# A change to a kernel

A Trainium2 kernel in raw Bass. Each change is traced through the code before it is run; then its result is given, and at the end why.

## The inputs

From the reference program:

~~~python
D_MODEL = 1024
BATCH = 1
SEQ = 512
DEPTH = 2
GRID_W = 64
CTX_LEN = 256
N_MIXERS = 2
N_SSD_LAYERS = (DEPTH + N_MIXERS - 1) // N_MIXERS
N_ATTN_LAYERS = DEPTH // N_MIXERS
EPS = 1e-6
SSD_EXPAND = 2
D_INNER = SSD_EXPAND * D_MODEL
SSD_HEADDIM = 64
SSD_HEADS = D_INNER // SSD_HEADDIM
SSD_GROUPS = 8
SSD_HPG = SSD_HEADS // SSD_GROUPS
D_STATE = 128
CONV_W = 5
SSD_CHUNK = 128
CONV_DIM = D_INNER + 2 * SSD_GROUPS * D_STATE
SSD_IN_DIM = 2 * D_INNER + 2 * SSD_GROUPS * D_STATE + 2 * SSD_HEADS
HEAD_DIM = 64
N_Q_HEADS = D_MODEL // HEAD_DIM
N_KV_HEADS = 4
Q_PER_KV = N_Q_HEADS // N_KV_HEADS
D_ATTN = N_Q_HEADS * HEAD_DIM
QKV_DIM = (N_Q_HEADS + 2 * N_KV_HEADS) * HEAD_DIM
ROPE_AXIS_DIM = HEAD_DIM // 2
ROPE_THETA = 10000.0
Q_BLOCK = 128
N_EXPERTS = 16
D_EXPERT = D_MODEL
EC_CAPACITY = 2
DEPTH_2 = 1
CHUNK = 64
N_MEM = 256
BRANCH_WIDTH = 512
N_BRANCH = 3
LRU_WIDTH = BRANCH_WIDTH
LRU_BLOCKS = 8
LRU_BLOCK = LRU_WIDTH // LRU_BLOCKS
CONV_WIDTH = 4
LRU_C = 8.0
def setup_inputs(seed=0):
    out = dict(first_inputs(seed))
    for name, value in second_inputs(seed + 1).items():
        if name != "x":
            out[name + "_2"] = value
    return out
def setup_inputs(seed=0):
    import zlib
    import numpy as np
    out = dict(_drawn_inputs(seed))
    spreads = {}
    factors = {'attn_q_norm_w': 8.0,
     'attn_k_norm_w': 8.0,
     'lru_b_a_2': 22.642,
     'lru_b_x_2': 8.0,
     'pool_scale_2': 4.909,
     'b_gate_2': 8.0,
     'g_mix_post_2': 3.454,
     'g_mem_pre_2': 4.44,
     'g_mem_kv_2': 2.959,
     'g_mem_post_2': 13.894,
     'g_ffn_pre_2': 11.422,
     'g_ffn_post_2': 22.021}
    for name, (base, spread) in spreads.items():
        noise = np.random.default_rng([zlib.crc32(name.encode()), seed]).standard_normal(out[name].shape)
        drawn = base * np.exp(spread * noise) if base else spread * noise
        out[name] = __import__('jax').numpy.asarray(drawn.astype(out[name].dtype))
    for name, factor in factors.items():
        out[name] = (out[name] * factor).astype(out[name].dtype)
    return out
~~~

## The kernel

This version passes the check below. Parts that the changes do not touch are left out, as marked.

~~~python
import itertools
from contextlib import ExitStack
import numpy as np
import concourse.bass as bass
from concourse import mybir
F32 = mybir.dt.float32
F32R = mybir.dt.float32r
BF16 = mybir.dt.bfloat16
ALU = mybir.AluOpType
ACT = mybir.ActivationFunctionType
AX = mybir.AxisListType
P = 128
D = 1024
KD = D // P
LAT, CTX = 512, 256
# ... lines 16 to 18 left out
EPS = 1e-6
HALF = 512
# ... lines 21 to 29 left out
PADW = LATP + CTX + 2 * PADL
# ... lines 31 to 36 left out
SLOTS = 3
# ... lines 38 to 42 left out
CUTS = 4
# ... lines 44 to 48 left out
class Ring:
# ... lines 50 to 53 left out
        self.done = env.marks
# ... lines 55 to 66 left out
        first, before = len(self.ends), self.marks
# ... lines 68 to 72 left out
        before, blocks_before, out = self.marks, self.blocks_p, []
        self.done_ahead, self.ahead = self.ahead, 0
        for blocks in chunks:
# ... lines 76 to 85 left out
    def cut_high(self, eng, blocks, views, m):
        k, ks, cols, _ = blocks[m]
        if m == 0 or blocks[m - 1][0] != k:
            self.wait(eng, k)
        if m >= CUTS:
            eng.wait_ge(self.done, blocks[m - CUTS][3])
        src, hi = views[k][:, ks, cols], self.part(self.hi, m, ks, cols)
        if eng is self.act:
            return eng.activation(hi, src, ACT.Copy)
        return eng.tensor_copy(hi, src)
    def cut_low(self, pool, blocks, views, m):
        k, ks, cols, _ = blocks[m]
        hi, lo = self.part(self.hi, m, ks, cols), self.part(self.lo, m, ks, cols)
        pool.tensor_tensor(lo, views[k][:, ks, cols], hi, ALU.subtract).then_inc(self.low_p, 1)
    def cut(self, pool, blocks, views):
        for m in range(len(blocks)):
# ... lines 102 to 111 stand in the diff
            self.cut_low(pool, [(k, ks, cols, 0)] * (m + 1), {k: src}, m)
        self.ahead = len(blocks)
    def cut_after(self, act, blocks, views, m, marks):
        while m < len(blocks) and (m < CUTS or blocks[m - CUTS][3] <= marks):
            self.cut_high(act, blocks, views, m).then_inc(self.high_s, 1)
            m += 1
        return m
    def cut_rest(self, pool, blocks, views):
        for m in range(self.done_ahead, len(blocks)):
            self.highs += 1
            pool.wait_ge(self.high_s, self.highs)
            self.cut_low(pool, blocks, views, m)
    def part(self, x, m, ks, cols):
# ... lines 125 to 137 left out
class Stream:
    def __init__(self, env, layer, slots, landed):
        self.ins, self.layer, self.slots, self.landed = env.ins, layer, slots, landed
# ... lines 141 to 143 left out
    def load_to(self, sp, end):
        for n in range(self.loaded, min(end, CHUNKS * E)):
            e, c = divmod(n, CHUNKS)
            name, part = (("moe_w1", "moe_w3")[c % 2], c // 2) if c < 4 else ("moe_w2", c - 4)
# ... lines 148 to 156 left out
        self.env = env
        self.at = base
    def __enter__(self):
        self.es = ExitStack()
        self.bank = self.env.sem_banks[self.env.stage % 2]
# ... lines 162 to 165 left out
    def sb(self, name, shape):
        size = int(np.prod(shape[1:]))
        self.at += size
        assert self.at <= AREA, (name, self.at)
        return carve(self.env, self.at - size, shape)
    def sbr(self, name, shape, dtype=F32R):
        self.at = -(-self.at // 8) * 8
        self.at += int(np.prod(shape[1:]))
        return carve_r(self.env, f"{name}_{self.env.stage}", self.at - int(np.prod(shape[1:])), shape, dtype)
    def sem(self, name):
        num = self.bank[self.n]
        self.n += 1
        return self.es.enter_context(self.env.nc.semaphore(f"{name}_{self.env.stage}", num))
# ... lines 179 to 182 left out
        def _(pool):
            pool.sem_clear(range(other[0], other[-1] + 1))
# ... lines 185 to 187 left out
def carve(env, at, shape):
    size = int(np.prod(shape[1:]))
    assert at + size <= AREA
    v = env.area[0:shape[0], at:at + size]
    if len(shape) == 3:
        v = v.rearrange("p (a b) -> p a b", a=shape[1])
    elif len(shape) == 4:
        v = v.rearrange("p (a b c) -> p a b c", a=shape[1], b=shape[2])
    return v
def carve_r(env, name, at, shape, dtype=F32R):
    size = int(np.prod(shape[1:]))
    assert at + size <= AREA and at % 8 == 0, (name, at, size)
    env.tiles += 1
    return env.nc.alloc_sbuf_tensor_at(f"{name}_{env.tiles}", shape, dtype, offset=env.area_at + 4 * at)[:]
# ... lines 202 to 213 left out
def setup(env):
    nc, ins = env.nc, env.ins
    with Stage(env, 0) as st:
# ... lines 217 to 222 left out
        at = 0
        for name, n in PARAM_ROWS:
            env.col_at[name] = at
            src = flat_rows(ins[name])
            done = 0
# ... lines 228 to 232 left out
        block = st.block()
        ps = env.ps
        @block.sync
        def _(sp):
            env.ring_.load_to(sp, 1)
            for i, s in enumerate(env.xin):
                sp.dma_start(env.x0[:, i, :], s).then_inc(env.x0_in, 16)
            env.ring_.load_to(sp, SLOTS)
# ... lines 241 to 266 left out
        def _(pe):
            pe.wait_ge(masks, 2)
            pe.wait_ge(loaded, 16 * (len(pieces) + 1))
            for t in range(tiles):
                pe.transpose(ps[:, t, 0:P], rows[:, t, :], env.ident[:]).then_inc(turned, 1)
        @block.vector
        def _(dve):
            for t in range(tiles):
                dve.wait_ge(turned, t + 1)
                dve.tensor_copy(env.cols[:, t * P:(t + 1) * P], ps[:, t, 0:P]).then_inc(copied, 1)
        @block.scalar
        def _(act):
            act.wait_ge(masks, 1)
            for src, t, r, k in pieces:
                act.dma_start(rows[r:r + k, t, :], src).then_inc(loaded, 16)
            act.dma_start(env.dtb[:], ins["ssd_dt_bias"].rearrange("a b c -> a (b c)")
                          .partition_broadcast(P)).then_inc(loaded, 16)
            act.wait_ge(loaded, 16 * (len(pieces) + 1))
            act.wait_ge(copied, 1)
            for v in range(2):
                act.activation(env.cond[:, :, v], env.cols[:, 8 * v:8 * v + 8], ACT.Silu)
def col(env, name, i=0):
    a = env.col_at[name] + i
    return env.cols[:, a:a + 1]
class Modulate:
    def __init__(self, env, st, chunks, banks, keep=()):
        self.env, self.chunks, self.banks, self.keep = env, chunks, banks, keep
        self.n = len(chunks)
        self.cond, self.pick = st.sb("padded_conditions", [P, KD, 32]), st.sb("pick_rows", [P, 2])
        self.part = st.sb("partial_rows", [P, HALF])
# ... lines 297 to 305 left out
    def place(self, i):
# ... lines 307 to 321 left out
        env, bank = self.env, self.banks[0]
# ... lines 323 to 333 left out
    def copy(self, act, i):
# ... lines 335 to 337 left out
        act.activation(self.part, self.env.ps[:, self.banks[0], :], ACT.Copy).then_inc(self.copied, 1)
    def sums(self, pe, i):
# ... lines 340 to 342 left out
        pe.matmul(self.env.ps[0:2, self.banks[1], :], self.pick, self.part, start=True, stop=True).then_inc(self.summed, 1)
# ... lines 344 to 356 left out
        env, (layer, c) = self.env, self.chunks[i]
# ... lines 358 to 368 left out
    def store(self, sp):
        for i, (layer, c) in enumerate(self.chunks):
            if c // 2 in self.keep:
                sp.wait_ge(self.added, i + 1)
                sp.dma_start(self.env.mod_dram[layer, :, c * HALF:(c + 1) * HALF], self.rows[:, self.place(i)]).then_inc(self.stored, 16)
    def kept(self, sp):
        sp.wait_ge(self.stored, 16 * sum(c // 2 in self.keep for _, c in self.chunks))
def prologue(env, base, hT):
    ps, ring = env.ps, env.ring_
# ... lines 378 to 380 left out
    with Stage(env, base) as st:
        mod = Modulate(env, st, [(0, c) for c in (0, 2, 1, 3)], (4, 5))
        whole = st.sb("features", [P, 4, HALF])
        junk = st.sb("squares", [P, D])
        ss, rstd = st.sb("mean_square", [P, NT]), st.sb("rstd", [P, NT])
# ... lines 386 to 388 left out
        at = [mod.end(i) for i in range(mod.n)]
        block = st.block()
        @block.sync
        def _(sp):
            mod.start(sp)
            ring.load_to(sp, len(ring.ends) + SLOTS)
        @block.gpsimd
        def _(pool):
            mod.prepare(pool)
            for n, (o, m, u, k) in enumerate(groups):
                pool.wait_ge(out, n + 1)
                pool.tensor_copy(hh[:, k, o:o + m], whole[:, n % 4, 0:m]).then_inc(high, 1)
# ... lines 401 to 430 left out
        def _(act):
            for i in range(NT):
                act.wait_ge(env.x0_in, 16 * NT)
                act.drain()
                act.activation(junk, x[:, i, :], ACT.Square, scale=float(D) ** -0.5, accum_out=ss[:, i:i + 1]).then_inc(squared, 1)
            act.wait_ge(eps_in, 1)
            act.activation(rstd, ss, ACT.Sqrt).then_inc(rooted, 1)
# ... lines 438 to 440 left out
            for i in range(NT):
                act.activation(x[:, i, :], x[:, i, :], ACT.Copy, scale=rstd[:, i:i + 1]).then_inc(scaled, 1)
            act.wait_ge(mod.filed, 2)
            for n, (o, m, u, k) in enumerate(groups):
# ... lines 445 to 451 left out
                act.activation(whole[:, n % 4, 0:m], ps[:, n % 4, 0:m], ACT.Identity, scale=mc(1, u, k), bias=mc(0, u, k)).then_inc(out, 1)
# ... lines 453 to 476 left out
def norm_turn(env, base, src, hT, groups, width=D, token_out=None, load=None, keep=None, ssd=False, ahead=(), first=None, tiled=False):
    parts = isinstance(hT, tuple)
    ps, ring = env.ps, env.ring_
    nt = sum(g[1] for g in groups)
    kd = width // P
    with Stage(env, base) as st:
# ... lines 483 to 485 left out
        else:
            squares = st.sb("squares", [P, width])
            junk = lambda i: squares
        ss = st.sb("mean_square", [P, nt])
# ... lines 490 to 503 left out
        block = st.block()
# ... lines 505 to 523 left out
        def _(pool):
            if ssd:
                pool.wait_ge(d_in, 16)
                for i in range(nt):
                    pool.wait_ge(xt_in[i % 2], 16 * (i // 2 + 1))
                    v = xb[:, i % 2, :].rearrange("p (h e) -> p h e", e=HD)
                    pool.tensor_tensor(v, v, dsk.unsqueeze(2).broadcast_to([P, H, HD]), ALU.mult).then_inc(dx, 1)
            if ahead:
                if tiled:
                    pool.wait_ge(scaled, nt)
                ring.cut_ahead(pool, ahead)
        @block.scalar
        def _(act):
            if first is not None:
                for i in range(nt + 1):
                    if i < nt:
                        act.drain()
                        act.activation(squares, src[:, i, :], ACT.Square, scale=float(width) ** -0.5,
                                       accum_out=ss1[:, i:i + 1]).then_inc(squared1, 1)
# ... lines 543 to 545 left out
            for i in range(nt + 2):
                if i < nt:
# ... lines 548 to 554 left out
                    act.activation(junk(i), src[:, t0 + i, :], ACT.Square, scale=float(width) ** -0.5,
                                   accum_out=ss[:, i:i + 1]).then_inc(squared, 1)
# ... lines 557 to 563 left out
            for gi, (_, m, sc, sh) in enumerate(groups):
                for k in range(kd):
# ... lines 566 to 569 left out
                    elif parts:
# ... lines 571 to 573 left out
                        act.activation(whole[:, n % 2, 0:m * P], ps[:, n % 8, 0:m * P], ACT.Identity,
                                       scale=sc(k), bias=sh(k) if sh else 0.0).then_inc(out[n % 2], 1)
                    elif k % 2 == 1:
                        act.wait_ge(turned, n + 1)
                        o = groups[gi][0] * P
                        act.activation(hT[:, k, o:o + m * P], ps[:, n % 8, 0:m * P], ACT.Identity,
                                       scale=sc(k), bias=sh(k) if sh else 0.0).then_inc(out[1], 1)
# ... lines 581 to 673 left out
def ssd_project(env, t, base):
    ps, ring, ins = env.ps, env.ring_, env.ins
    nz, nx = DI // HALF, (DI + 2 * G * NS) // HALF
    ft = nx * 4
    with Stage(env, base) as st:
# ... lines 679 to 698 left out
        first, at = len(ring.ends), []
        parts = [[(all_k, slice(0, 2 * H), 2)]] + [marked(HALF)] * nz + [[(all_k, slice(f * P, (f + 1) * P), 2) for f in range(4)]] * nx
        m0, b0, blocks = ring.marks, ring.blocks_p, []
# ... lines 702 to 705 left out
        load = lambda sp, n: ring.load_to(sp, first + 1 + 2 * n + SLOTS)
# ... lines 707 to 711 left out
        block = st.block()
# ... lines 713 to 815 left out
        def _(pool):
            mod.prepare(pool)
            ring.cut(pool, blocks, views)
# ... lines 819 to 857 left out
        def _(dve):
# ... lines 859 to 884 left out
            width = PADW - 4
# ... lines 886 to 906 left out
    ps = env.ps
# ... lines 908 to 953 left out
        block = st.block()
# ... lines 955 to 1192 left out
def project_add(env, base, X, hT, kd, gate=None, norm=None, load=None, out=None, ahead=None):
    ps, ring = env.ps, env.ring_
    nk = -(-kd // KD)
    with Stage(env, base) as st:
        spread = st.sb("row_weights", [P, D])
        o = st.sb("product", [P, NL, D])
        junk = st.sb("squares", [P, HALF])
        ss = st.sb("mean_squares", [P, 3, NL])
# ... lines 1201 to 1203 left out
        cuts, m0, b0 = ring.take_cut([[(slice(k, k + 2), slice(0, HALF), NL if c == nk - 1 and k + 2 == ks else 1)
# ... lines 1205 to 1209 left out
        block = st.block()
        @block.gpsimd
        def _(pool):
            ring.cut_rest(pool, cuts, views)
        @block.sync
        def _(sp):
            sp.dma_start(spread, (norm if gate is None else gate).partition_broadcast(P)).then_inc(row_in, 16)
            for i, s in load or ():
                sp.dma_start(X[:, i, :], s).then_inc(x_in, 16)
            ring.load_to(sp, len(ring.ends) + SLOTS)
            if ahead is not None:
                ahead(sp)
            if out is not None:
                for j in range(NL):
                    sp.wait_ge(summed, j + 1)
                    sp.dma_start(out[j * P:(j + 1) * P, :], X[:, j, :]).then_inc(stored, 16)
                sp.wait_ge(stored, 16 * NL)
        @block.tensor
        def _(pe):
            for m, (_, ks, cols, _) in enumerate(cuts):
                n, q = m // pairs, m % pairs
                pe.wait_ge(ring.low_p, b0 + m + 1)
                hi, lo = (ring.part(x, m, ks, cols) for x in (ring.hi, ring.lo))
                for j in range(NL):
                    for k in (2 * q, 2 * q + 1):
                        mm = products(pe, ps[:, 4 * n + j, :], tuple(x[:, k, j * P:(j + 1) * P] for x in hT),
                                      (hi[:, k % 2, :], lo[:, k % 2, :]), k == 0, k == kd - 1)
                    if q == pairs - 1 or j == NL - 1:
                        mm.then_inc(ring.done, 1)
# ... lines 1239 to 1298 left out
    ps, ring = env.ps, env.ring_
# ... lines 1300 to 1305 left out
        block = st.block()
        quad = lambda x, b: x[:, 4 * b:4 * b + 4, :].rearrange("p a b -> p (a b)")
        bank = lambda p, b: ps[:, 4 * (p % 2) + b, :]
        @block.sync
        def _(sp):
            for p, i in enumerate(order):
                if p >= 2:
                    sp.wait_ge(squared, p - 1)
                sp.dma_start(zb[:, p % 2, :], env.z_dram[i, :, :]).then_inc(zt_in[p % 2], 16)
            ring.load_to(sp, len(ring.ends) + SLOTS)
# ... lines 1316 to 1333 left out
        def _(act):
            for p, i in enumerate(order):
                act.wait_ge(gated, p + 1)
                act.drain()
                act.activation(zb[:, p % 2, :], y[:, i, :], ACT.Square, scale=float(DI) ** -0.5,
                               accum_out=rstd[:, i:i + 1]).then_inc(squared, 1)
                for b in range(4):
                    act.wait_ge(turned, 4 * p + b + 1)
                    act.activation(quad(parts[i][0], b), bank(p, b), ACT.Copy).then_inc(high, 1)
            act.wait_ge(eps_in, 1)
            act.activation(rstd, rstd, ACT.Sqrt).then_inc(rooted, 1)
        @block.tensor
        def _(pe):
            for p, i in enumerate(order):
                pe.wait_ge(gated, p + 1)
                for b in range(4):
                    if p >= 2:
                        pe.wait_ge(low, 4 * (p - 2) + b + 1)
                    for k in range(4):
                        a = (4 * b + k) * P
                        tr = pe.transpose(bank(p, b)[:, k * P:(k + 1) * P], y[:, i, a:a + P], env.ident[:])
                    tr.then_inc(turned, 1)
def ssd_out(env, base, X, rstd, parts, gates, load):
    ps, ring = env.ps, env.ring_
# ... lines 1358 to 1363 left out
        cuts, m0, b0 = ring.take_cut([[(slice(k, k + 2), slice(0, HALF), NT if c == 1 and k == KD - 2 else 1)
                                       for k in range(0, KD, 2)] for _ in range(2) for c in range(2)])
        views = {cuts[0][0] + n: ring.view(cuts[0][0] + n, KD, HALF) for n in range(4)}
        gain = lambda m, q: col(env, "ssd_norm_w", 2 * (m % pairs) + q)
        h0 = ring.highs
        ring.highs += len(cuts)
        block = st.block()
        @block.sync
        def _(sp):
            for u, r in enumerate(gates):
                sp.dma_start(rows[:, u, :], r.partition_broadcast(P)).then_inc(rows_in, 16)
            for i, src in load:
                sp.dma_start(X[:, i, :], src).then_inc(x_in, 16)
            ring.load_to(sp, len(ring.ends) + SLOTS)
        @block.tensor
        def _(pe):
            for m, (_, ks, cols, _) in enumerate(cuts):
                n, q = m // pairs, m % pairs
                pe.wait_ge(ring.low_p, b0 + m + 1)
                hi, lo = (ring.part(x, m, ks, cols) for x in (ring.hi, ring.lo))
                for i in range(NT):
                    if n == 1 and q == 0:
                        pe.wait_ge(out, i + 1)
                    for k in (2 * q, 2 * q + 1):
                        mm = products(pe, ps[:, i, :], tuple(x[:, k, :] for x in parts[i]), (hi[:, k % 2, :], lo[:, k % 2, :]),
                                      k == 0, k == kd - 1)
                    if q == pairs - 1 or i == NT - 1:
                        mm.then_inc(ring.done, 1)
        @block.scalar
        def _(act):
            for m, (k, ks, cols, _) in enumerate(cuts):
                if m == 0 or cuts[m - 1][0] != k:
                    ring.wait(act, k)
                if m >= CUTS:
                    act.wait_ge(ring.done, cuts[m - CUTS][3])
                hi = ring.part(ring.hi, m, ks, cols)
                for q in range(2):
                    mm = act.activation(hi[:, q, :], views[k][:, ks.start + q, :], ACT.Copy, scale=gain(m, q))
                mm.then_inc(ring.high_s, 1)
# ... lines 1403 to 1429 left out
    ps = env.ps
# ... lines 1431 to 1436 left out
        junk = st.sb("squares", [P, D])
        ss, rstd = st.sb("mean_square", [P, nt]), st.sb("rstd", [P, nt])
# ... lines 1439 to 1459 left out
        block = st.block()
        parts = [(0, 6, 0, NL)] + ([(1, 0, 0, NC)] if nt > NL else [])
        @block.sync
        def _(sp):
            sp.dma_start(rw, env.ins["moe_router_w"][layer].rearrange("(k p) e -> p k e", p=P)).then_inc(w_in, 16)
            if nt > NL:
                sp.dma_start(env.sum_dram[layer][0:nt * P, :].rearrange("(t p) d -> p t d", p=P), X[:, 0:nt, :]).then_inc(kept, 16)
            start(sp)
            sp.wait_ge(stored, 16 * nt)
            if nt > NL:
                sp.wait_ge(kept, 16)
        @block.gpsimd
        def _(pool):
            pool.memset(rws, 0.0).then_inc(padded, 1)
            pool.memset(aff, -1.0).then_inc(cleared, 1)
# ... lines 1475 to 1630 left out
def experts_columns(env, layer, X, nt, stream):
    ps, ring = env.ps, env.ring_
    L, R = PICK
    ctx = nt > NL
    segs = [(0, L)] + ([(L, R)] if ctx else [])
    S = sum(m for _, m in segs)
# ... lines 1637 to 1651 left out
        used, read = st.sem("inputs_used"), st.sem("outputs_used")
# ... lines 1653 to 1657 left out
        block = st.block()
# ... lines 1659 to 1833 left out
def experts_combined(env, layer, X, stream):
    ps, ring = env.ps, env.ring_
    L = PICK[0]
    with Stage(env, NL * D) as st:
# ... lines 1838 to 1845 left out
        used, read = st.sem("inputs_used"), st.sem("outputs_used")
# ... lines 1847 to 1850 left out
        block = st.block()
# ... lines 1852 to 1874 left out
        def _(pool):
            for e in range(E):
                if e >= 2:
                    pool.wait_ge(turned, e - 1)
                where = bass.IndirectOffsetOnAxis(ap=env.picks[0:L, e:e + 1], axis=0)
                pool.indirect_dma_start(out=rows_in[e % 2], out_offset=None, in_=env.xn_dram[layer],
                                        in_offset=where).then_inc(gathered[e % 2], 16)
                if e == 1:
                    pool.iota(tokens_, pattern=[[1, LAT]], base=0, channel_multiplier=0,
                              allow_small_or_imprecise_dtypes=True).then_inc(numbered, 1)
# ... lines 1885 to 1948 left out
        def _(act):
            def gathered_out(e):
                act.wait_ge(turned, e + 1)
                for k in range(KD):
                    last = act.activation(xg[:, k * L:(k + 1) * L], ps[:, T + k // 4, k % 4 * L:(k % 4 + 1) * L], ACT.Identity,
                                          scale=env.modc[:, 3, 0, k:k + 1], bias=env.modc[:, 2, 0, k:k + 1])
# ... lines 1955 to 1996 left out
    ring = [env.ring[:, (env.moe_at[layer] + c) % SLOTS, :] for c in range(SLOTS)]
# ... lines 1998 to 2012 left out
def project(env, base, jobs, mix=None):
    ps, ring = env.ps, env.ring_
    with Stage(env, base) as st:
        left = st.sem("sums_copied")
        closes = lambda kd, ks: ks.stop == kd
        cuts, m0, b0 = ring.take_cut([[(ks, cols, len(groups) if closes(kd, ks) else 1) for ks, cols, groups in blocks]
# ... lines 2019 to 2025 left out
        block = st.block()
        @block.sync
        def _(sp):
            ring.load_to(sp, len(ring.ends) + SLOTS)
            if mix is not None:
                sp.wait_ge(zeroed, 1)
                for m, name in enumerate(("lru_w_a_2", "lru_w_x_2")):
                    for b in range(2):
                        src = env.ins[name][0].rearrange("(c b) i j -> b i c j", b=2)[b]
                        dst = mix.wg[b * 64:(b + 1) * 64, m, :].rearrange("p (c j) -> p c j", c=4)[:, :, b * 64:(b + 1) * 64]
                        sp.dma_start(dst, src).then_inc(w_in, 16)
                sp.wait_ge(w_in, 64)
        @block.gpsimd
        def _(pool):
            ring.cut_rest(pool, cuts, views)
# ... lines 2041 to 2120 left out
ALL_K = slice(0, KD)
# ... lines 2122 to 2133 left out
    ps = env.ps
# ... lines 2135 to 2142 left out
        block = st.block()
        tiles = lambda n: n % NL + 1
        keys = lambda n: tiles(n) * P
        both = lambda n: ps[:, 2 * (n % 2):2 * (n % 2) + 2, 0:keys(n)]
        rows = [slice(r * HD, (r + 1) * HD) for r in range(2)]
        @block.sync
        def _(sp):
            env.ring_.load_to(sp, len(env.ring_.ends) + SLOTS)
# ... lines 2151 to 2238 left out
    ps = env.ps
# ... lines 2240 to 2247 left out
        block = st.block()
# ... lines 2249 to 2253 left out
        def _(sp):
            env.ring_.load_to(sp, len(env.ring_.ends) + SLOTS)
        @block.gpsimd
        def _(pool):
            env.ring_.cut_ahead(pool, [(slice(k, k + 2), slice(0, HALF)) for k in range(0, 4, 2)])
# ... lines 2259 to 2352 left out
    ps = env.ps
# ... lines 2354 to 2364 left out
        block = st.block()
# ... lines 2366 to 2374 left out
        def _(sp):
            env.ring_.load_to(sp, len(env.ring_.ends) + SLOTS)
        @block.gpsimd
        def _(pool):
            env.ring_.cut_ahead(pool, [(slice(k, k + 2), slice(0, HALF)) for k in range(0, 8, 2)])
# ... lines 2380 to 2499 left out
def project_qkv(env, base, q, kv, h, qT, kT):
    ps, ins, ring = env.ps, env.ins, env.ring_
# ... lines 2502 to 2504 left out
    with Stage(env, base) as st:
        sq = st.sb("squares", [P, 4 * HALF])
        ss = st.sb("head_rms", [P, 3, 32])
# ... lines 2508 to 2515 left out
        cuts, m0, b0, marks, ahead = [], ring.marks, ring.blocks_p, [], ring.ahead
# ... lines 2517 to 2523 left out
        block = st.block()
# ... lines 2525 to 2540 left out
        def _(sp):
            sp.dma_start(wq, ins["attn_q_norm_w"][0].partition_broadcast(P)).then_inc(w_in, 16)
            sp.dma_start(wk, ins["attn_k_norm_w"][0].partition_broadcast(P)).then_inc(w_in, 16)
            sp.dma_start(cos, ins["rope_cos"].rearrange("(t p) c -> p t c", p=P)).then_inc(w_in, 16)
            sp.dma_start(sin, ins["rope_sin"].rearrange("(t p) c -> p t c", p=P)).then_inc(w_in, 16)
            mod.start(sp)
            ring.load_to(sp, len(ring.ends) + SLOTS)
            mod.store(sp)
            mod.kept(sp)
        @block.gpsimd
        def _(pool):
            for m in range(ahead, len(cuts)):
                if m == CUTS:
                    mod.prepare(pool)
                ring.highs += 1
                pool.wait_ge(ring.high_s, ring.highs)
                ring.cut_low(pool, cuts, views, m)
# ... lines 2558 to 2617 left out
        def _(act):
            def root(j):
                act.wait_ge(eps_in, j + 1)
                act.activation(ss[:, j, 0:ns[j]], ss[:, j, 0:ns[j]], ACT.Sqrt).then_inc(rooted, 1)
            n_ = ring.cut_after(act, cuts, views, ahead, m0)
            marks = m0
            for j, (dst, a, nt) in enumerate(jobs):
# ... lines 2625 to 2631 left out
                for t in range(nt):
                    marks += 1
                    act.wait_ge(ring.done, marks)
                    act.activation(dst[:, t, a:a + HALF], ps[:, (g0[j] + t) % 6, :], ACT.Copy).then_inc(left, 1)
# ... lines 2636 to 2650 left out
        def _(dve):
# ... lines 2652 to 2656 left out
            def scale(j, x, nt, nh, wait):
# ... lines 2658 to 2665 left out
                dve.tensor_scalar(r, r, 1.0 / HD, EPS, ALU.mult, ALU.add).then_inc(eps_in, 1)
# ... lines 2667 to 2722 left out
class Gates:
    def __init__(self, env, st, h, chunks, banks, bufs, gs=None):
        ring = env.ring_
        self.env, self.h, self.chunks, self.banks, self.bufs = env, h, chunks, banks, bufs
# ... lines 2727 to 2730 left out
        self.cuts, self.m0, self.b0 = ring.take_cut([[(ALL_K, tile(f), 1) for f in range(4)] for _ in chunks])
# ... lines 2732 to 2735 left out
        ring = self.env.ring_
# ... lines 2737 to 2739 left out
    def products(self, pe, u):
        ring = self.env.ring_
# ... lines 2742 to 2748 left out
        mm.then_inc(ring.done, 1)
    def sigmoid(self, act, u):
        dg, n = self.chunks[u // 4] // 3, self.chunks[u // 4] % 3
        act.wait_ge(self.env.ring_.done, self.m0 + u + 1)
        if u >= self.bufs:
            act.wait_ge(self.stored[u % self.bufs], 16 * (u // self.bufs))
        act.activation(self.gs[:, u % self.bufs, :], self.env.ps[:, self.banks[u % 2], :], ACT.Sigmoid,
                       bias=col(self.env, "b_gate_2", n * KD + dg * 4 + u % 4)).then_inc(self.ready, 1)
        self.highs(act, u + 1)
    def store(self, sp):
        ring = self.env.ring_
# ... lines 2760 to 2768 left out
def recurrence(env, base, wg, ua, softplus, gate, yT, h, chunks, vT, v, wi):
    ps, ins = env.ps, env.ins
    with Stage(env, base) as st:
# ... lines 2772 to 2774 left out
        sums, sig, th, done = st.sem("gate_sums"), st.sem("sigmoids"), st.sem("tanh_sqrt"), st.sem("tile_done")
        gates = Gates(env, st, h, chunks, (4, 5), 1, gs=env.tri[:].rearrange("p a b -> p (a b)").unsqueeze(1))
        turned = st.sem("values_turned")
        block = st.block()
        @block.sync
        def _(sp):
            gates.store(sp)
        @block.gpsimd
        def _(pool):
            for u in range(gates.n):
                gates.low(pool, u)
# ... lines 2786 to 2804 left out
        def _(act):
            gates.highs(act, 0)
            for pair in ((0, 1), (2, 3)):
                for c in pair:
                    act.wait_ge(sums, c + 1)
                    if c >= 2:
                        act.wait_ge(done, c - 1)
# ... lines 2812 to 2826 left out
        def _(dve):
            for c in range(4):
# ... lines 2829 to 2840 left out
                dve.tensor_tensor(u, u, q, ALU.mult).then_inc(done, 1)
# ... lines 2842 to 2845 left out
def index_masks(env, base, qi, ki, wi, mask, pooled, yT, r, h, chunks):
    ps = env.ps
    heads, chunk, top_k = 8, 64, 128
    with Stage(env, base) as st:
        both = st.sb("scores_and_left_to_pick", [P, 2, 2, LAT])
# ... lines 2851 to 2855 left out
        logit, relu, used = st.sem("logits"), st.sem("relu_done"), st.sem("relu_used")
        gates = Gates(env, st, h, chunks, (4, 5), 2)
        block = st.block()
        order = [(t, h) for t in range(NL) for h in range(heads)]
        @block.sync
        def _(sp):
            sp.dma_start(wp, env.ins["w_pool_2"][0].rearrange("g c d -> c g d")).then_inc(w_in, 16)
            gates.store(sp)
# ... lines 2864 to 2882 left out
        def _(pool):
            for u in range(gates.n):
                gates.low(pool, u)
        @block.scalar
        def _(act):
            def relus(a, b):
                for n in range(a, b):
                    t = n // heads
                    act.wait_ge(logit, n + 1)
                    if n >= 4:
                        act.wait_ge(used, n - 3)
                    act.activation(r[:, n % 4, 0:(t + 1) * P], ps[:, n % 4, 0:(t + 1) * P], ACT.Relu, scale=64 ** -0.5).then_inc(relu, 1)
# ... lines 2895 to 2904 left out
        def _(dve):
            dve.tensor_scalar(w8, wi, heads ** -0.5, None, ALU.mult)
            n = 0
            for t in range(NL):
# ... lines 2909 to 2911 left out
                for h in range(heads):
                    dve.wait_ge(relu, n + 1)
                    if h == 0:
                        dve.tensor_scalar(s, r[:, n % 4, 0:keys], w8[:, t, h:h + 1], None, ALU.mult).then_inc(used, 1)
                    else:
                        dve.scalar_tensor_tensor(s, r[:, n % 4, 0:keys], w8[:, t, h:h + 1], s, ALU.mult, ALU.add).then_inc(used, 1)
# ... lines 2918 to 2921 left out
                if t == 0:
                    dve.tensor_scalar(mask[:, t, 0:keys], s, NEG / 2, -1e30, ALU.is_lt, ALU.mult)
                    continue
                a = s
                for k in range(top_k // 8):
                    b = work[:, k % 2, 0:keys]
                    dve.max(top, a)
                    dve.drain()
                    dve.match_replace(b, top, a, NEG)
                    dve.drain()
                    a = b
# ... lines 2933 to 2965 stand in the diff
                        mm = pe.matmul(ps[:, 4 * (c % 2) + f, :], w[:, k, tile(f)], branches[n][:, k, :], start=k == 0, stop=k == 3)
# ... lines 2967 to 2974 stand in the diff
                    m = acc[:, f, :]
                    dst = m if n == 0 else tmp[:, f % 2, :]
                    if n == 0:
                        dve.drain()
                    dve.tensor_tensor(dst, gs[:, c % 2, f, :], ps[:, 4 * (c % 2) + f, :], ALU.mult).then_inc(used, 1)
                    if n > 0:
                        dve.drain()
                        dve.tensor_tensor(m, m, tmp[:, f % 2, :], ALU.add)
                    if n == 2:
                        hi, lo = (x[:, dg * 4 + f, :] for x in merged)
                        dve.drain()
# ... lines 2986 to 2988 left out
def ffn_hidden(env, base, h, a):
    ps, ring = env.ps, env.ring_
    tiles = FF // P
    sizes = [min(4, tiles - 4 * c) for c in range(-(-tiles // 4))]
    with Stage(env, base) as st:
        sg = st.sb("silu_gate", [P, 4, LAT])
        whole = st.sbr("hidden", [P, 2, LAT], F32)
        act_s, used = st.sem("silu_done"), st.sem("ups_used")
        cuts, m0, b0 = ring.take_cut([[(ALL_K, tile(f), 1) for f in range(m)] for m in sizes for _ in range(2)])
        views = {cuts[0][0] + n: ring.view(cuts[0][0] + n, KD, sizes[n // 2] * P) for n in range(2 * len(sizes))}
        block = st.block()
        @block.sync
        def _(sp):
            ring.load_to(sp, len(ring.ends) + SLOTS)
        @block.tensor
        def _(pe):
            for c, m in enumerate(sizes):
                for part in range(2):
                    for f in range(m):
                        if c >= 1:
                            pe.wait_ge(*((act_s, 4 * (c - 1) + f + 1) if part == 0 else (used, 4 * (c - 1) + f + 1)))
                        n = 8 * c + part * m + f
                        pe.wait_ge(ring.low_p, b0 + n + 1)
                        hi, lo = (ring.part(x, n, ALL_K, tile(f)) for x in (ring.hi, ring.lo))
                        for k in range(KD):
                            mm = products(pe, ps[:, 4 * part + f, :], (hi[:, k, :], lo[:, k, :]), tuple(x[:, k, :] for x in h),
                                          k == 0, k == KD - 1)
                        mm.then_inc(ring.done, 1)
# ... lines 3017 to 3022 stand in the diff
            for c, m in enumerate(sizes):
                for f in range(m):
                    act.wait_ge(ring.done, m0 + 8 * c + f + 1)
                    if c >= 1:
                        act.wait_ge(used, 4 * (c - 1) + f + 1)
                    act.activation(sg[:, f, :], ps[:, f, :], ACT.Silu).then_inc(act_s, 1)
                    n = ring.cut_after(act, cuts, views, n, m0 + 8 * c + f + 1)
                for f in range(m):
                    n = ring.cut_after(act, cuts, views, n, m0 + 8 * c + m + f + 1)
        @block.vector
        def _(dve):
            for c, m in enumerate(sizes):
                for f in range(m):
                    dve.wait_ge(ring.done, m0 + 8 * c + m + f + 1)
                    dve.wait_ge(act_s, 4 * c + f + 1)
                    w, hi, lo = whole[:, f % 2, :], a[0][:, 4 * c + f, :], a[1][:, 4 * c + f, :]
                    dve.tensor_tensor(w, sg[:, f, :], ps[:, 4 + f, :], ALU.mult).then_inc(used, 1)
                    dve.drain()
                    dve.tensor_copy(hi, w)
                    dve.drain()
                    dve.tensor_tensor(lo, w, hi, ALU.subtract)
def build(nc, ins, out):
    env = Env()
    env.nc, env.ins, env.out, env.stage, env.col_at = nc, ins, out, 0, {}
    def dram(name, shape):
        return nc.dram_tensor(name, shape, F32).ap()
    env.mod_dram = dram("mod_rows_dram", (2, 2, 6 * D))
    env.gate_dram = dram("gate_dram", (24, P, LAT))
    env.rows_dram = dram("rows_dram", (NL, P, D))
    env.xn_dram = [dram(f"normed_rows{i}", (n, D)) for i, n in enumerate((TOK, LAT))]
    env.sum_dram = [dram(f"summed_rows{i}", (n, D)) for i, n in enumerate((TOK, LAT))]
    env.z_dram = dram("z_dram", (NT, P, DI))
    env.x_dram = dram("x_dram", (NT, P, DI))
    env.b_dram = dram("b_dram", (NT, P, G * NS))
    env.bt_dram = dram("bt_dram", (P, G, TOK))
    env.ct_dram = dram("ct_dram", (P, G, TOK))
    def kview(w, cols):
        return w[:, cols].rearrange("(k p) n -> p k n", p=P)
    with ExitStack() as es:
        sb = lambda name, shape: es.enter_context(nc.sbuf_tensor(name, shape, F32))
        env.tiles, env.area_at = 0, -(-nc.sbuf_base // 32) * 32
        env.area = sb("area", [P, AREA])
        env.ring = sb("ring", [P, SLOTS, SLOT])
        env.parts_at = -(-nc.sbuf_base // 32) * 32
        env.parts = sb("weight_parts", [P, 2, CUTS * CUT])
        env.hi = nc.alloc_sbuf_tensor_at("weights_high", [P, CUTS, CUT], F32R, offset=env.parts_at)
        env.lo = nc.alloc_sbuf_tensor_at("weights_low", [P, CUTS, CUT], F32R, offset=env.parts_at + 4 * CUTS * CUT)
        env.cols = sb("param_columns", [P, 3 * P])
        env.ident, env.ones, env.iota = sb("identity", [P, P]), sb("ones", [P, P]), sb("iota", [P, 16])
        env.picks = es.enter_context(nc.sbuf_tensor("picked_rows", [PICKS, E], mybir.dt.uint32))
        env.gates, env.gates_c = sb("picked_gates", [P, E]), sb("picked_context_gates", [2 * PICK[1], E])
        env.tokens = sb("picked_tokens", [P, E])
        env.spots = es.enter_context(nc.sbuf_tensor("picked_half_rows", [P, E], mybir.dt.uint32))
        env.spots_c = es.enter_context(nc.sbuf_tensor("picked_context_half_rows", [2 * PICK[1], E], mybir.dt.uint32))
        env.ident_b = es.enter_context(nc.sbuf_tensor("identity_bf16", [P, P], BF16))
        env.mask_b = es.enter_context(nc.sbuf_tensor("order_mask", [P, 2, P], BF16))
        env.tri = sb("triangles", [P, 4, P])
# ... lines 3080 to 3083 left out
        env.marks = es.enter_context(nc.semaphore("matmul_marks"))
# ... lines 3085 to 3179 left out
        NLD = NL * D
# ... lines 3181 to 3183 left out
        spent = at = 3 * NLD
        part, place = {}, {}
# ... lines 3186 to 3208 left out
        jobs.append((KD, 2 * HD, [twice(part["k"], HD, vT[HD:P, :])]))
        jobs.append(wide("qi", 0))
        jobs.append((KD, HD + 8, [twice(part["ki"], 8, vT[0:8, :])]))
        mix = Env()
        mix.wg, mix.ua = carve(env, place["yb"], [P, 2, 4 * P]), carve(env, place["yb"] + 8 * P, [P, 4, LAT])
        mix.lx, mix.pool, mix.softplus = part["lx"], part["pool"], carve(env, AREA - LAT - 8, [P, 4])
        scratch = place["yb"] + 8 * P + 4 * LAT
        project(env, scratch, jobs, mix)
        recurrence(env, scratch, mix.wg, mix.ua, mix.softplus, part["gate"], part["ya"], hp, (0, 1), vT, part["v"], part["wi"])
        mask = carve_r(env, "mask", spent, [P, NL, LAT], BF16)
        index_masks(env, place["yc"], part["qi"], part["ki"], part["wi"], mask, part["pool"], part["yb"], part["gate"], hp,
# ... lines 3220 to 3233 stand in the diff
        oT = tuple(carve_r(env, "outputs_parts", at + (8 + 4 * n) * LAT, [P, 4, LAT]) for n in range(2))
        at += 16 * LAT
        ms = slice(0, NM * P)
        project(env, at, [(KD, HALF, [features(hp, tile(f), all_, copy_to(qT[:, f, :])) for f in range(4)]),
                          (KD, HALF, [features(mh, tile(f), ms, copy_to(kT[:, f, :])) for f in range(4)]),
                          (KD, HALF, tokens(mh, half, [(t_, copy_to(v[:, t_, :])) for t_ in range(NM)]))])
        heads = [(qT[:, h, :], kT[:, h, :], [v[:, m, h * P:(h + 1) * P] for m in range(NM)], tuple(x[:, h, :] for x in oT)) for h in range(4)]
        attend_heads(env, at, heads, NM * P, P ** -0.5, P)
        project_add(env, at, X, oT, 4, norm=ins["g_mem_post_2"][0])
        norm_turn(env, 3 * NLD, X, hp, [(0, NL, lambda k: col(env, "g_ffn_pre_2", k), None)], keep=env.rows_dram,
# ... lines 3244 to 3246 left out
        project_add(env, NLD, X, ah, FF // P, norm=ins["g_ffn_post_2"][0],
                    load=[(i, env.rows_dram[i, :, :]) for i in range(NL)], out=out[0])
# ... lines 3249 to 3277 left out
~~~

## The check

Each version is built for the chip and then run in the instruction-level simulator with its race detector on. The run must end, and the outputs must be finite and agree with the reference within bounds. A version can fail by a data race, a semaphore race, a deadlock, NaN or inf, wrong values, a read of memory that it has not written, or a refusal by the build. The simulator fills memory that was never written with NaN and refuses most reads of bytes that still belong to an earlier tile. The race detector takes semaphore waits and drains, with what follows from them, as order. Queue order serves between TensorE's matmuls and transposes, except in the row-tile case below; on another engine it does not order a compute instruction's write after an earlier compute instruction's read, whatever the distance. It also counts as data races, when nothing orders them, two engines on one PSUM bank and 32-partition quadrant, reads included; two matmuls from different row tiles of one tiling mode into one bank and quadrant; and two Pool instructions in which different Q7 cores both read or both write the same 16 partitions, the cores being counted from each operand's start partition. A wait on an engine's compute instruction covers its earlier compute instructions. Most reads of SBUF or PSUM bytes last written under another tensor's name are refused, padding included.

## Change 1, to the kernel above

~~~diff
--- before.py
+++ after.py
@@ -102,10 +102,12 @@
             self.cut_high(pool, blocks, views, m)
             pool.drain()
             self.cut_low(pool, blocks, views, m)
-    def cut_ahead(self, pool, blocks):
+    def cut_ahead(self, pool, blocks, spent=None):
         k = len(self.ends)
         self.wait(pool, k)
         for m, (ks, cols) in enumerate(blocks):
+            if spent is not None:
+                pool.wait_ge(self.done, spent[m - CUTS][3])
             src = self.view(k, self.plan[k].shape[1], self.plan[k].shape[2])
             pool.tensor_copy(self.part(self.hi, m, ks, cols), src[:, ks, cols])
             pool.drain()
@@ -2933,33 +2935,70 @@
                 dve.tensor_tensor(mask[:, t, 0:keys], a, s, ALU.is_ge)
                 dve.drain()
                 dve.tensor_scalar(mask[:, t, 0:keys], mask[:, t, 0:keys], -1e30, None, ALU.mult)
-def merge(env, base, branches, acc, merged):
+def merge(env, base, branches, acc, merged, memory):
     ps, ring = env.ps, env.ring_
     with Stage(env, base) as st:
         gs = st.sb("gates", [P, 2, 4, LAT])
         tmp = st.sb("gated", [P, 2, LAT])
         used = st.sem("ups_used")
         gates_in = [st.sem("even_gates_in"), st.sem("odd_gates_in")]
+        mem, mem_parts, squares, mem_src = memory
+        nm, width = len(mem_src), len(mem_src) * P
+        ss = st.sb("memory_mean_square", [P, nm])
+        mem_in, mem_squared, mem_eps, mem_rooted = st.sem("memory_in"), st.sem("memory_squared"), st.sem("memory_eps_in"), st.sem("memory_rooted")
+        mem_inverse, mem_scaled, mem_turned = st.sem("memory_rstd"), st.sem("memory_scaled"), st.sem("memory_turned")
+        mem_high, mem_low = st.sem("memory_high_parts"), st.sem("memory_low_parts")
         first, m0 = ring.take([4] * 6)
         block = st.block()
+        mem_at = lambda k: ps[:, 6 + k // 2 % 2, k % 2 * width:(k % 2 + 1) * width]
+        gain = lambda k: col(env, "g_mem_kv_2", k)
         @block.sync
         def _(sp):
             for c in range(6):
                 if c >= 2:
                     sp.wait_ge(used, 4 * (c - 1))
                 sp.dma_start(gs[:, c % 2, :, :], env.gate_dram[4 * c:4 * c + 4, :, :].rearrange("f p t -> p f t")).then_inc(gates_in[c % 2], 16)
+                if c == 0:
+                    for i, src in enumerate(mem_src):
+                        sp.dma_start(mem[:, i, :], src).then_inc(mem_in, 16)
                 ring.load_to(sp, first + c + SLOTS)
             ring.load_to(sp, len(ring.ends) + SLOTS)
         @block.gpsimd
         def _(pool):
             env.ring_.cut_ahead(pool, [(slice(k, k + 2), slice(0, HALF)) for k in range(0, 8, 2)])
+        @block.scalar
+        def _(act):
+            act.wait_ge(mem_in, 16 * nm)
+            for i in range(nm):
+                act.drain()
+                act.activation(squares, mem[:, i, :], ACT.Square, scale=float(D) ** -0.5, accum_out=ss[:, i:i + 1]).then_inc(mem_squared, 1)
+            act.wait_ge(mem_eps, 1)
+            act.activation(ss, ss, ACT.Sqrt).then_inc(mem_rooted, 1)
+            act.wait_ge(mem_inverse, 1)
+            for i in range(nm):
+                act.activation(mem[:, i, :], mem[:, i, :], ACT.Copy, scale=ss[:, i:i + 1]).then_inc(mem_scaled, 1)
+            for k in range(KD):
+                act.wait_ge(mem_turned, k // 4 + 1)
+                act.activation(mem_parts[0][:, k, :], mem_at(k), ACT.Copy, scale=gain(k)).then_inc(mem_high, 1)
         @block.tensor
         def _(pe):
+            def turn_memory(a):
+                pe.wait_ge(mem_scaled, nm)
+                for k in range(4 * a, 4 * a + 4):
+                    for i in range(nm):
+                        tr = pe.transpose(mem_at(k)[:, i * P:(i + 1) * P], mem[:, i, k * P:(k + 1) * P], env.ident[:])
+                tr.then_inc(mem_turned, 1)
             for c in range(6):
                 n = c % 3
                 ring.wait(pe, first + c)
                 w = ring.view(first + c, 4, HALF)
+                if c == 3:
+                    pe.wait_ge(used, 8)
+                if c in (1, 3):
+                    turn_memory(c // 2)
                 for f in range(4):
+                    if c in (1, 3) and f >= 2:
+                        pe.wait_ge(mem_low, 4 * (c // 2) + 2 * (f - 1))
                     if c >= 2:
                         pe.wait_ge(used, 4 * (c - 2) + f + 1)
                     for k in range(4):
@@ -2967,8 +3006,19 @@
                     mm.then_inc(ring.done, 1)
         @block.vector
         def _(dve):
+            def lows_of_memory(a):
+                for k in range(4 * a, 4 * a + 4):
+                    dve.wait_ge(mem_high, k + 1)
+                    dve.scalar_tensor_tensor(mem_parts[1][:, k, :], mem_at(k), gain(k), mem_parts[0][:, k, :],
+                                             ALU.mult, ALU.subtract).then_inc(mem_low, 1)
+            dve.wait_ge(mem_squared, nm)
+            dve.tensor_scalar(ss, ss, EPS, None, ALU.add).then_inc(mem_eps, 1)
+            dve.wait_ge(mem_rooted, 1)
+            dve.reciprocal(ss, ss).then_inc(mem_inverse, 1)
             for c in range(6):
                 dg, n = c // 3, c % 3
+                if c in (1, 3):
+                    lows_of_memory(c // 2)
                 dve.wait_ge(gates_in[c % 2], 16 * (c // 2 + 1))
                 for f in range(4):
                     dve.wait_ge(ring.done, m0 + 4 * c + f + 1)
@@ -3017,6 +3067,7 @@
         @block.gpsimd
         def _(pool):
             ring.cut_rest(pool, cuts, views)
+            ring.cut_ahead(pool, [(slice(k, k + 2), slice(0, HALF)) for k in range(0, 6, 2)], cuts)
         @block.scalar
         def _(act):
             n = ring.cut_after(act, cuts, views, ring.done_ahead, m0)
@@ -3220,14 +3271,15 @@
                     (2, 3, 4, 5))
         attend_masked_pairs(env, place["yc"] + 4 * LAT, part["q"], part["k"], part["v"], mask, part["yc"], HD ** -0.5)
         mT = tuple(carve_r(env, "merged_parts", spent + n * NLD, [P, KD, LAT]) for n in range(2))
-        merge(env, NLD, [part["ya"], part["yb"], part["yc"]], carve(env, spent + 2 * NLD, [P, 4, LAT]), mT)
+        NM = 2
+        mem_parts_at = -(-(place["yc"] + 4 * LAT) // 8) * 8
+        mh = tuple(carve_r(env, "memory_parts", mem_parts_at + n * NM * D, [P, KD, NM * P]) for n in range(2))
+        mem_at = NLD + 4 * LAT * 2 + 2 * LAT + 8
+        merge(env, NLD, [part["ya"], part["yb"], part["yc"]], carve(env, spent + 2 * NLD, [P, 4, LAT]), mT,
+              (carve(env, mem_at, [P, NM, D]), mh, carve(env, mem_at + NM * D, [P, D]),
+               [ins["mem_2"][0, i * P:(i + 1) * P, :] for i in range(NM)]))
         project_add(env, 5 * NLD, X, mT, KD, norm=ins["g_mix_post_2"][0])
-        NM = 2
-        mem = carve(env, 3 * NLD, [P, NM, D])
-        mh = tuple(carve_r(env, "memory_parts", 3 * NLD + (1 + n) * NM * D, [P, KD, NM * P]) for n in range(2))
-        at = 3 * NLD + 3 * NM * D
-        norm_turn(env, at, mem, mh, [(0, NM, lambda k: col(env, "g_mem_kv_2", k), None)],
-                  load=[(i, ins["mem_2"][0, i * P:(i + 1) * P, :]) for i in range(NM)])
+        at = 3 * NLD
         norm_turn(env, at, X, hp, [(0, NL, lambda k: col(env, "g_mem_pre_2", k), None)], ahead=[(ALL_K, tile(f)) for f in range(2)],
                   tiled=True)
         qT, kT, v = carve(env, at, [P, 4, LAT]), carve(env, at + 4 * LAT, [P, 4, NM * P]), carve(env, at + 6 * LAT, [P, NM, LAT])
~~~

### Trace

1. The diff, hunk by hunk:
   - `cut_ahead` gains `spent` and waits on `self.done` for `spent[m - CUTS][3]`.
   - `merge` gains `memory` and its stage tile `ss` [P, 2].
   - `merge` gains nine semaphores.
   - `mem_at(k)` uses PSUM banks 6 and 7.
   - SP loads two memory tiles after the first gate load.
   - A new scalar block squares, roots, scales in place and writes `mem_parts[0]`.
   - PE turns memory before c = 1 and c = 3, and its f = 2, 3 products wait on `mem_low`.
   - DVE adds EPS, takes the reciprocal and writes `mem_parts[1]`.
   - `ffn_hidden` cuts three weight blocks ahead.
   - The caller moves memory, its parts and the squares, drops one `norm_turn`, and sets `at = 3 * NLD`.

2. `cut_ahead` in `ffn_hidden`: does the reuse of weight parts wait for PE? With `CUTS` = 4, m = 0, 1, 2 selects `cuts[-4][3]`, `cuts[-3][3]`, `cuts[-2][3]`. Those are completion marks of late blocks, waited on `self.done`, which is `env.marks`. The match of slot m to cut -4 + m needs a cut total divisible by four. The total is `2 * tiles`, and the value of FF is left out, so that point stays open. The later consumer, `project_add`, calls `cut_rest` from `done_ahead`. Its scalar side is left out.

3. Memory load and statistics. `mem_in` reaches 16 * 2 = 32, and ACT waits for 32, the full total of both DMAs. The Squares go to one `squares` tile with `act.drain()` before each, so the second write follows the first. `mem_squared` goes to 2. DVE waits for 2, adds EPS to both columns of `ss`, and raises `mem_eps`. ACT waits for it, takes the root and raises `mem_rooted`. DVE waits, takes the reciprocal and raises `mem_inverse`. ACT waits before using `ss` as its scale. Each write of `ss` is waited for.

4. In-place scale: can ACT write `mem[:, i, :]` while its own Square still reads it? Queue order alone would not settle that under the stated check. The wait on `mem_eps` does: DVE raised it after `mem_squared` reached 2, which covers both Squares. The scaled copies raise `mem_scaled` to 2, and PE waits for 2 before any transpose. The scale pointer and the input are both SBUF, legal for ACT.

5. PE and the product banks. Products for c use `4 * (c % 2) + f`: c = 0 banks 0 to 3, c = 1 banks 4 to 7, c = 2 banks 0 to 3, c = 3 banks 4 to 7. For k = 0 to 3, `mem_at` gives bank 6 columns 0:256, bank 6 columns 256:512, bank 7 columns 0:256, bank 7 columns 256:512. At c = 1, f = 2 (bank 6) waits for `mem_low` = 2, and f = 3 (bank 7) waits for 4. At c = 3, `used` must be 8, so DVE has read all c = 1 products, and f = 2, 3 wait for `mem_low` 6 and 8. The second turning writes banks 6 and 7 again. DVE's lows of k = 0 to 3 waited for the highs of those k, so ACT's first four reads are finished too. PE against either reader is closed.

6. Does this order stop? DVE does `lows_of_memory(0)` after its c = 0 work, which PE gives without any memory wait. PE's first turning needs only ACT. `lows_of_memory(1)` comes after c = 2 on DVE, and PE's second turning needs `used` = 8, given before then. PE's c = 2 products are already issued at that point. ACT needs only `mem_turned` 1 and 2, both reached. SP's load waits on `used` do not depend on a later memory step. No cycle appears.

7. Next, ACT against DVE on the turned rows. Is each bank read by only one engine at a time?
   - ACT, per k: `act.wait_ge(mem_turned, k // 4 + 1)` then `act.activation(mem_parts[0][:, k, :], mem_at(k), ...).then_inc(mem_high, 1)`.
   - DVE, per k: `dve.wait_ge(mem_high, k + 1)` then a `scalar_tensor_tensor` reading `mem_at(k)`, raising `mem_low`.
   - k = 0: ACT reads bank 6 columns 0:256 on all partitions, and `mem_high` becomes 1.
   - k = 1: ACT waits only for `mem_turned` >= 1, already true, and reads bank 6 columns 256:512.
   - Meanwhile DVE at k = 0 waits only for `mem_high` >= 1 and reads bank 6 columns 0:256.

   Nothing orders DVE's read for k = 0 against ACT's read for k = 1. ACT has no wait on `mem_low`, and DVE's wait stops at 1, not 2. The columns differ, but bank and quadrants are the same.

8. Does a disjoint column range or read against read excuse it? The Trainium skill's page "PSUM — Partial Sum Buffer" says two engines on one bank and quadrant collide even when both read and even at disjoint columns. The check counts reads too. The same pair recurs with k = 2 and 3 in bank 7, k = 4 and 5 in bank 6, and k = 6 and 7 in bank 7. Could DVE's c = 0 work delay low 0 until ACT has read k = 1? That is only timing; no semaphore makes it an order.

9. Space in `merge`. The stage starts at NLD = 4096; `gs` takes 4096 words, `tmp` 1024 and `ss` 2, ending at 9218. `mem_at` is 4096 + 4096 + 1024 + 8 = 9224, clear of `ss`. Memory ends at 11272 and squares at 12296. That passes 3 * NLD = 12288 by eight words, where `mT` may start if `spent` is still 12288. The squares are junk, and DVE's first `mT` write follows its wait on `mem_squared`, so even that overlap is ordered. The places of the branches are in left-out lines.

10. DVE operands: one PSUM tensor, one SBUF tensor, one pointer scalar in SBUF; within the one-PSUM-input limit. Both tensors and the scalar start at partition 0. `mem_parts` is carved once under each name and later read through the same `mh`.

11. Forecast: the numbers come out right in value terms and the waits unwind. The first fault met should be the PSUM bank conflict in bank 6 between DVE's low of k = 0 and ACT's high of k = 1, unordered on every schedule. The `ffn_hidden` part reuse is only an open point behind it.

Verdict before the run: it fails with a data race (chance of passing: 4 in 100).

### Result

The version failed with a data race.

~~~text
PsumBankConflict: PSUM bank conflict (core 0): DVE READ(ps) and the earlier Activation READ(ps) both use PSUM bank 6, partitions 0-31, and nothing orders them: the earlier instruction is Activation instruction #1820 and engine DVE is only synchronized with Activation instructions through #1819.
Prior Instruction I-21413 : ACT Activation wait:S[memory_turned_20]>=1 out=[dt.float32r@memory_parts_26_21351_set+256:[[2048, 128], [1, 256]]] in=[dt.float32@ps_set+3328:[[4096, 128], [1, 256]], 0, dt.float32@param_columns_set+81:[[384, 128], [1, 1]], 0] func=ActivationFunctionType.Copy  update:S[memory_high_parts_20]++1
Current Instruction I-21589 : DVE TensorScalarPtr wait:S[memory_high_parts_20]>=1 out=[dt.float32r@memory_parts_27_21352_set:[[2048, 128], [1, 256]]] in=[dt.float32@ps_set+3072:[[4096, 128], [1, 256]], dt.float32@param_columns_set+80:[[384, 128], [1, 1]], dt.float32r@memory_parts_26_21351_set:[[2048, 128], [1, 256]]] op0=AluOpType.mult reverse0=False op1=AluOpType.subtract reverse1=False apply_transpose=False is_tensor_scalar_addr=False is_scalar_tensor_tensor=True is_tensor_tensor_scan=False negate_second_output=False  update:S[memory_low_parts_20]++1
~~~

## Trying a fix

Step 7 found it: `Activation instruction #1820` is ACT's read for k = 1, the DVE read is k = 0 with `memory_high_parts_20` at 1, both in `PSUM bank 6`. DVE's wait must count both of the bank's highs; the same line serves all four pairs.

~~~diff
--- before.py
+++ after.py
@@ -3009,5 +3009,5 @@
             def lows_of_memory(a):
                 for k in range(4 * a, 4 * a + 4):
-                    dve.wait_ge(mem_high, k + 1)
+                    dve.wait_ge(mem_high, k + 2 - k % 2)
                     dve.scalar_tensor_tensor(mem_parts[1][:, k, :], mem_at(k), gain(k), mem_parts[0][:, k, :],
                                              ALU.mult, ALU.subtract).then_inc(mem_low, 1)
~~~

The waits become 2, 2, 4, 4, 6, 6, 8, 8, so both ACT reads of a bank precede DVE's first. ACT never waits on `mem_low`, so no cycle arises, and the second turning still follows the first lows through `used` at 8. The new wait takes no space or semaphore. What may still show is the reuse of weight parts in `ffn_hidden`, which rests on left-out values, or the memory's placement; both seem likely sound. Chance of passing: 83 in 100.

The patched version passed the check.

The run confirms that `k + 2 - k % 2` cures the bank conflict; the patched version was not run on a chip. Within each turning, ACT has read both halves of a bank before DVE starts on it, while work in the other bank may still overlap. Only the overlap inside one bank is given up. No other printed line shows the slip. The `ffn_hidden` hunk ran with it and drew no error, but the argument for its part reuse still rests on left-out values.

## Why change 1 failed

The deciding rule is that two engines may not use one PSUM bank and quadrant unordered, reads included. The check states it, and so does the Trainium skill's page "PSUM — Partial Sum Buffer". Before the change `merge` did not turn memory at all: its printed uses of PSUM were PE's products and DVE's reads of them. A separate `norm_turn` did that work.

The PSUM page measured ScalarE and VectorE reads in one bank and quadrant raising the error on every execute, mostly with wrong data, even at disjoint columns. On a chip the unordered reads of this kernel could collide in the same way whenever they overlap; this kernel was not run there.

The trace in hindsight. Steps 7 and 8 decided it and hold: the first found the missing order, and the second rightly refused disjoint columns or read against read as an excuse.

Step 2 rested on left-out FF and scalar lines and named no second fault. The patched version keeps that `cut_ahead` call and passed, so the check found no fault there; the arithmetic stays unseen. Step 9 rested on the left-out branch places; those carves also stay in the patched version.

Steps 5 and 6 still hold after the patch. PE's waits on `mem_low` are unchanged, and DVE's longer wait adds no cycle because ACT does not wait on `mem_low`.

To carry over. When two engines follow each other through several pieces of one PSUM bank and quadrant, check that the leader's next access, read or write, is ordered against the follower's current one. A follower's wait that counts only its own piece leaves the leader's next access there unordered, unless the leader in turn waits for the follower.
